# A change to a kernel

A Trainium2 kernel in raw Bass. Each change is traced through the code before it is run; then its result is given, and at the end why.

## The inputs

From the reference program:

~~~python
D_MODEL = 1024
BATCH = 1
SEQ = 1024
DEPTH = 2
S5_WIDTH = D_MODEL // 2
S5_GROUP = 16
S5_GROUPS = S5_WIDTH // S5_GROUP
S5_STATE = 64
ATTN_HEADS = 8
HEAD_DIM = 64
ATTN_WIDTH = ATTN_HEADS * HEAD_DIM
IDX_HEADS = 8
IDX_DIM = 64
TOPK_MAX = 256
Q_BLOCK = 128
ROPE_THETA = 500000.0
ROPE_DIM = HEAD_DIM // 4
MIX_WIDTH = S5_WIDTH + ATTN_WIDTH
IN_SPLITS = (S5_WIDTH, ATTN_WIDTH, HEAD_DIM, HEAD_DIM, IDX_HEADS * IDX_DIM, IDX_DIM, IDX_HEADS)
IN_WIDTH = sum(IN_SPLITS)
POOL_WINDOWS = (2, 4, 8, 16)
POOL_GROUP = D_MODEL // len(POOL_WINDOWS)
N_EXPERTS = 64
TOP_K = 8
N_EXPERT_GROUPS = 8
TOPK_GROUPS = 4
EXPERT_DIM = 256
SHARED_DIM = 256
ROUTED_SCALE = 2.5
ROW_BLOCK = 128
N_EVEN = (DEPTH + 1) // 2
N_ODD = DEPTH // 2
EPS = 1e-6
kernel_name = 'hybrid_s5_dsa_pool_moe_trunk'
~~~

The reference program's inputs, by name, type and shape:

~~~text
x: float32 [1, 1024, 1024]
c: float32 [1, 1024]
positions: int32 [1, 1024]
mix_norm_g: float32 [2, 1024]
mix_mod_w: float32 [2, 1024, 3072]
mix_mod_b: float32 [2, 3072]
ffn_norm_g: float32 [2, 1024]
ffn_mod_w: float32 [2, 1024, 3072]
ffn_mod_b: float32 [2, 3072]
hyb_w_in: float32 [1, 1024, 1736]
hyb_w_out: float32 [1, 1024, 1024]
s5_lambda_re: float32 [1, 32, 64]
s5_lambda_im: float32 [1, 32, 64]
s5_log_dt: float32 [1, 32]
s5_b_re: float32 [1, 32, 64, 16]
s5_b_im: float32 [1, 32, 64, 16]
s5_c_re: float32 [1, 32, 16, 64]
s5_c_im: float32 [1, 32, 16, 64]
s5_d: float32 [1, 32, 16]
s5_glu_w: float32 [1, 32, 16, 16]
s5_glu_b: float32 [1, 32, 16]
attn_q_norm_g: float32 [1, 64]
attn_k_norm_g: float32 [1, 64]
pool_w: float32 [1, 4, 256, 256]
pool_scale: float32 [1, 1024]
router_w: float32 [2, 1024, 64]
router_bias: float32 [2, 64]
exp_w_gate: float32 [2, 64, 1024, 256]
exp_w_up: float32 [2, 64, 1024, 256]
exp_w_down: float32 [2, 64, 256, 1024]
sh_w_gate: float32 [2, 1024, 256]
sh_w_up: float32 [2, 1024, 256]
sh_w_down: float32 [2, 256, 1024]
~~~

## The kernel

This version passes the check below. Parts that the changes do not touch are left out, as marked.

~~~python
from contextlib import ExitStack, nullcontext
import numpy as np
import concourse.bass as bass
from concourse import mybir
F32 = mybir.dt.float32
BF16 = mybir.dt.bfloat16
F32R = mybir.dt.float32r
I32 = mybir.dt.int32
U32 = mybir.dt.uint32
ALU = mybir.AluOpType
ACT = mybir.ActivationFunctionType
AX = mybir.AxisListType.X
P = 128
D = 1024
SEQ = 1024
TILES = SEQ // P
# ... lines 17 to 20 left out
CHUNKS = SEQ // CH
HALF_G = GROUPS // 2
HEADS, HD = 8, 64
TOPK = 256
# ... lines 25 to 29 left out
E, TK, F = 64, 8, 256
BLOCKS = 128
LOOKED = BLOCKS + 2
SURE = SEQ * TK // P
# ... lines 34 to 38 left out
def constants():
    i = np.arange(P)
    parts = {
# ... lines 42 to 44 left out
        "causal": np.where(i[None, :] <= i[:, None], 0.0, NEG),
# ... lines 46 to 48 left out
        "padrow": i[:, None] + SEQ + 1.0,
# ... lines 50 to 53 left out
    for name, a in parts.items():
        at[name] = (n, n + a.shape[1])
        n += a.shape[1]
        cols.append(a.astype(np.float32))
# ... lines 58 to 74 left out
class Chain:
    def __init__(self, eng, sem):
        self.eng, self.sem, self.n = eng, sem, 0
    def step(self, ins):
        self.n += 1
        ins.then_inc(self.sem, 1)
        self.eng.wait_ge(self.sem, self.n)
# ... lines 82 to 85 left out
class Core:
    def __init__(self, nc, ctx, ap):
        self.nc, self.ctx, self.ap = nc, ctx, ap
# ... lines 89 to 96 left out
        self.x_rows = nc.dram_tensor("x_rows", (SEQ, D), F32).ap()
        self.h_rows = nc.dram_tensor("h_rows", (SEQ + P, D), F32).ap()
        self.moe_acc = [nc.dram_tensor(f"moe_acc{i}", (SEQ + P, D), F32).ap() for i in range(2)]
    def sb(self, name, shape, dt=F32, ctx=None):
        return (ctx or self.ctx).enter_context(self.nc.sbuf_tensor(name, shape, dt))
# ... lines 102 to 105 left out
    def sem(self, name):
        self.sems.append(self.nc.alloc_semaphore(name))
# ... lines 108 to 112 left out
    def c(self, name):
        a, b = AT[name]
        return self.cst[:, a:b]
# ... lines 116 to 119 left out
def load_and_modulate(k):
    nc, ap = k.nc, k.ap
    RING = 4
    with ExitStack() as ctx:
# ... lines 124 to 126 left out
        bias = k.sb("mod_bias", [1, 3 * D], ctx=ctx)
        gain = k.sb("mod_gain", [1, D], ctx=ctx)
        row = k.sb("mod_row", [1, 3 * D], ctx=ctx)
        total = [k.ps(f"mod_total{i}", [P, 512], ctx=ctx) for i in range(6)]
# ... lines 131 to 135 left out
        with nc.Block() as block:
            @block.sync
            def _(sp):
                sp.dma_start(c_col[:], ap["c"][0].rearrange("(p k) -> p k", k=KS)).then_inc(small_in, 16)
                sp.dma_start(k.cst[:], ap["const"]).then_inc(small_in, 16)
                sp.dma_start(bias[:], ap["mix_mod_b"][0].unsqueeze(0)).then_inc(small_in, 16)
# ... lines 142 to 157 left out
            def _(dve):
# ... lines 159 to 161 left out
                for s in range(KS):
                    dve.wait_ge(w_in[s % RING], 16 * (s // RING + 1))
                    c = k.c_silu[:, s:s + 1]
                    if s == 0:
                        ins = nc.vector.tensor_scalar(acc[:], ring[:, s % RING, :], c, None, ALU.mult)
                    else:
                        dve.wait_ge(w_used, s)
                        ins = nc.vector.scalar_tensor_tensor(acc[:], ring[:, s % RING, :], c, acc[:], ALU.mult, ALU.add)
                    ins.then_inc(w_used, 1)
                dve.wait_ge(summed, 1)
                for i, (src, dst) in enumerate([(0, 1), (1, 0), (2, 2)]):
                    for h in range(2):
                        lo = src * D + h * 512
                        ins = nc.vector.tensor_tensor(row[:, dst * D + h * 512:dst * D + h * 512 + 512],
                                                      total[2 * src + h][0:1, :], bias[:, lo:lo + 512], ALU.add)
                ch.step(ins)
# ... lines 178 to 180 left out
            def _(pe):
                pe.wait_ge(chain, 1)
                pe.wait_ge(w_used, KS)
                for i in range(6):
                    mm = nc.tensor.matmul(total[i][0:1, :], k.ones[:], acc[:, 512 * i:512 * i + 512],
                                          start=True, stop=True)
                mm.then_inc(summed, 1)
def normalise(k, m, h_out, name, permuted, hT=None, rows_out=False, extra=None):
    nc = k.nc
    with ExitStack() as ctx:
# ... lines 191 to 194 left out
        own = None if h_out is not None else k.sb(name + "_h", [P, 2, D], ctx=ctx)
# ... lines 196 to 201 left out
        def h(i):
            return h_out[:, i, :] if h_out is not None else own[:, i % 2, :]
# ... lines 204 to 287 left out
def route(k, layer, hT, routes, name):
    nc, ap = k.nc, k.ap
    TE = TILES * E
    with ExitStack() as ctx:
        w = k.sb(name + "_w", [P, KS, E], ctx=ctx)
        bias = k.sb(name + "_bias", [P, E], ctx=ctx)
# ... lines 294 to 298 left out
        top8 = k.sb(name + "_top8", [P, TILES, TK], ctx=ctx)
        total = k.sb(name + "_total", [P, TILES], ctx=ctx)
# ... lines 301 to 327 left out
        with nc.Block() as block:
            @block.sync
            def _(sp):
                sp.dma_start(w[:], ap["router_w"][layer].rearrange("(p s) e -> p s e", s=KS)).then_inc(w_in, 16)
                sp.dma_start(bias[:], spread(ap["router_bias"][layer])).then_inc(w_in, 16)
# ... lines 333 to 364 left out
            def _(dve):
# ... lines 366 to 370 left out
                ch.step(v.tensor_copy(before16[:], k.c("before")))
                dve.wait_ge(w_in, 32)
                dve.wait_ge(scored, 1)
                ch.step(v.tensor_tensor(grid(sel), grid(score), bias[:].unsqueeze(1).broadcast_to([P, TILES, E]), ALU.add))
                for n in range(64):
                    ins = v.max(best2[:, n * 8:n * 8 + 8], sel[:, n * 8:n * 8 + 8])
                ch.step(ins)
# ... lines 378 to 393 left out
                for i in range(TILES):
                    ins = v.max(top8[:, i, :], sel[:, i * E:(i + 1) * E])
                ch.step(ins)
                for i in range(TILES):
                    ins = v.match_replace(tmp[:, i * E:(i + 1) * E], top8[:, i, :], sel[:, i * E:(i + 1) * E], -3e38)
                ch.step(ins)
                ch.step(v.tensor_scalar(mask[:], tmp[:], -2e38, None, ALU.is_lt))
                ch.step(v.tensor_copy(mask16[:], grid(mask)))
                for i in range(TILES):
                    ins = v.tensor_tensor(seen16[:, i + 1, :], seen16[:, i, :], mask16[:, i, :], ALU.add)
                    if i < TILES - 1:
                        ch.step(ins)
                ins.then_inc(masked, 1)
                ch.step(v.tensor_tensor(score[:], score[:], mask[:], ALU.mult))
                ch.step(v.tensor_reduce(total[:], grid(score), AX, ALU.add))
                ch.step(v.reciprocal(total[:], total[:]))
                ch.step(v.tensor_scalar(total[:], total[:], 2.5, None, ALU.mult))
                ch.step(v.tensor_tensor(grid(score), grid(score), total[:].unsqueeze(2).broadcast_to([P, TILES, E]), ALU.mult))
# ... lines 412 to 429 left out
                for i in range(TILES):
                    ins = v.max(top8[:, i, :], tmp2[:, i * E:(i + 1) * E])
                ch.step(ins)
                for i in range(TILES):
                    keys = tmp2[:, i * E:(i + 1) * E].unsqueeze(1).broadcast_to([P, TK, E])
                    mine = top8[:, i, :].unsqueeze(2).broadcast_to([P, TK, E])
# ... lines 436 to 439 left out
                flat8 = top8[:].rearrange("p i j -> p (i j)")
# ... lines 441 to 460 left out
                for i in range(TILES):
# ... lines 462 to 469 left out
                    ins = v.tensor_tensor(hot_b[:, u, :, 1, :], blocks[:],
                                          weight8[:, lo:hi].unsqueeze(2).broadcast_to([P, TK, P]), ALU.mult)
                    ins.then_inc(hot, 1)
# ... lines 473 to 482 left out
def shared_expert(k, layer, hT, name):
    nc, ap = k.nc, k.ap
    acc = k.moe_acc[layer]
    with ExitStack() as ctx:
# ... lines 487 to 501 left out
        with nc.Block() as block:
            @block.sync
            def _(sp):
# ... lines 505 to 508 left out
                sp.dma_start(acc[SEQ:SEQ + P, :], zero[:]).then_inc(zero_out, 16)
                sp.dma_start(k.h_rows[SEQ:SEQ + P, :], zero[:]).then_inc(zero_out, 16)
# ... lines 511 to 568 left out
def experts(k, layer, routes, name):
# ... lines 570 to 573 left out
    with ExitStack() as ctx:
# ... lines 575 to 599 left out
        added, gather_set, add_set, pool_steps = (k.sem(f"{name}_{n}") for n in ("added", "gather_set", "add_set", "pool_steps"))
# ... lines 601 to 624 left out
        with nc.Block() as block:
# ... lines 626 to 662 left out
            def _(pool):
# ... lines 664 to 672 left out
                def add(b, half):
                    if not zero(b):
                        pool.wait_ge(added, 16 * b)
# ... lines 676 to 680 left out
                    pool.indirect_dma_start(out=acc, out_offset=bass.IndirectOffsetOnAxis(ap=add_at[:], axis=0),
                                            in_=y[half][:], in_offset=None, compute_op=ALU.add).then_inc(added, 16)
# ... lines 683 to 686 left out
                def step(b, half, n, sure):
                    with when(pool, b + 2, n, sure):
                        gather(b + 2, half)
                    if not zero(b):
                        after = look(pool, routes.following, b - 1, 0, E - 1)
                        with pool.If(after > 0):
                            rest_of_down(after % 2, after % STAGES, after + 1)
                        with when(pool, b - 1, n, sure):
                            add(b - 1, 1 - half)
# ... lines 696 to 699 left out
                pool.wait_ge(added, 16 * n)
# ... lines 701 to 741 left out
                def step(b, half, n, sure):
                    with when(pe, b, n, sure):
                        gate_up(b)
                    if not zero(b):
                        number = look(pe, routes.number, b - 1, 1, E)
                        at = (number + 1) % 2
                    with when(pe, b + 1, n, sure):
                        turn_rows(b + 1, 1 - half)
                    if not zero(b):
                        with when(pe, b - 1, n, sure):
                            down(b - 1, 1 - half, 0, number, at)
                    with when(pe, b, n, sure):
                        turn_hidden(b)
                    if not zero(b):
                        with when(pe, b - 1, n, sure):
                            down(b - 1, 1 - half, 1, number, at)
# ... lines 758 to 760 left out
            def _(act):
# ... lines 762 to 773 left out
                def y_back(b, half):
                    act.wait_ge(y_done, 2 * b + 1)
                    if not isinstance(b, int) or b >= 2:
                        act.wait_ge(added, 16 * (b - 1))
# ... lines 778 to 788 left out
                def step(b, half, n, sure):
                    after = look(act, routes.following, b, 0, E - 1)
                    after_next = look(act, routes.following, b + 1, 0, E - 1)
                    with when(act, b, n, sure):
                        silu_of(b)
                    with when(act, b + 1, n, sure):
                        round_rows(b + 1)
                    if not zero(b):
                        with when(act, b - 1, n, sure):
                            y_back(b - 1, 1 - half)
                    round_gate_up(b + 1, after_next)
                    with act.If(after > 0):
                        if not zero(b):
                            act.wait_ge(y_done, 2 * b)
                        round_weights(after % 2, after % STAGES, after, 2, dn_rounded)
# ... lines 804 to 809 left out
            def _(dve):
                def rest_of_rows(b):
                    for bank in range(2):
                        dve.wait_ge(rows_rounded, 2 * b + bank + 1)
                        part = slice(4 * bank, 4 * bank + 4)
# ... lines 815 to 821 left out
                def split_hidden(b, half):
                    dve.wait_ge(hid_turned, b + 1)
                    src = ps_t[:, 0:2 * P].rearrange("p (c t) -> p c t", c=2)
                    dve.tensor_copy(hid_hi[half][:], src).then_inc(hid_rounded, 1)
                    dve.wait_ge(hid_rounded, b + 1)
                    dve.tensor_tensor(hid_lo[half][:], src, hid_hi[half][:].bitcast(F32), ALU.subtract).then_inc(hid_split, 1)
                def y_back(b, half):
                    dve.wait_ge(y_done, 2 * b + 2)
                    if not isinstance(b, int) or b >= 2:
                        dve.wait_ge(added, 16 * (b - 1))
# ... lines 832 to 842 left out
                def step(b, half, n, sure):
                    with when(dve, b, n, sure):
                        hidden_of(b)
                    with when(dve, b + 1, n, sure):
                        rest_of_rows(b + 1)
                    with when(dve, b, n, sure):
                        split_hidden(b, half)
                    if not zero(b):
                        with when(dve, b - 1, n, sure):
                            y_back(b - 1, 1 - half)
                    rests_after(b + 1)
# ... lines 854 to 892 left out
def moe_front(k, layer, m, name, routes):
    with ExitStack() as inner:
        hT = k.sb(name + "_hT", [P, KS, SEQ], ctx=inner)
# ... lines 896 to 902 left out
def project_u(k, hT, u_rows, uT):
    nc, ap = k.nc, k.ap
    W5 = GROUPS * GH
    with ExitStack() as ctx:
# ... lines 907 to 910 left out
        with nc.Block() as block:
# ... lines 912 to 915 left out
            def _(pe):
                pe.wait_ge(w_in, 16)
                for j in range(CH):
                    if j >= 2:
                        pe.wait_ge(copied, j - 1)
                    for s in range(KS):
                        mm = pe.matmul(ps[j % 2][:], hT[:, s, j:SEQ:CH], w[:, s, :], start=(s == 0), stop=(s == KS - 1))
# ... lines 923 to 1006 left out
def s5(k, uT, rows, mixT, rotor, lam, mag):
# ... lines 1008 to 1010 left out
    with ExitStack() as ctx:
# ... lines 1012 to 1048 left out
        with nc.Block() as block:
# ... lines 1050 to 1163 left out
            def _(dve):
                ch = Chain(dve, chain)
                tt, ts, stt = dve.tensor_tensor, dve.tensor_scalar, dve.scalar_tensor_tensor
                T, B = slice(0, NS), slice(NS, P)
# ... lines 1168 to 1219 left out
                def half_tables(hf):
                    gsl = slice(hf * G, (hf + 1) * G)
# ... lines 1222 to 1227 left out
                    for j in range(CH + 1):
                        sel = slice(j, j + 1)
# ... lines 1230 to 1232 left out
                        ins = dve.tensor_tensor(t9[:, j], one(cc, 1), pj(3), ALU.mult)
                    ch.step(ins)
                    for j in range(CH + 1):
                        ins = dve.tensor_tensor(wbuf[:, :, 7 + j, :], wbuf[:, :, 7 + j, :], t9[:, j], ALU.add)
                    ch.step(ins)
                    for j in range(CH):
# ... lines 1239 to 1241 left out
                        ins = dve.tensor_tensor(t9[:, j], one(bb, 1), pj(1), ALU.mult)
                    ch.step(ins)
                    for j in range(CH):
                        ins = dve.tensor_tensor(vrev[:, :, 7 - j, :], vrev[:, :, 7 - j, :], t9[:, j], ALU.add)
                    ch.step(ins)
# ... lines 1247 to 1254 left out
                for q in range(NQ):
# ... lines 1256 to 1259 left out
                    gl = slice(4 * (q % 4), 4 * (q % 4) + 4)
                    gg = slice(4 * q, 4 * q + 4)
# ... lines 1262 to 1267 left out
                    src = bank[0][:].rearrange("p (g n) -> p g n", g=4)
                    dve.tensor_copy(m3[:, 0], src)
                    dve.tensor_copy(m3[:, 1, :, 0:NS], src[:, :, NS:P])
                    dve.tensor_copy(m3[:, 1, :, NS:P], src[:, :, 0:NS]).then_inc(m3_back, 1)
# ... lines 1272 to 1278 left out
                    for g in range(4):
                        ins = dve.tensor_tensor_scan(z[:, g, :], mag[:, 1, 4 * q + g:4 * q + g + 1].broadcast_to([P, CHUNKS]),
                                                     zt[:, g, :], 0.0, ALU.mult, ALU.add)
                    ins.then_inc(z_done, 1)
# ... lines 1283 to 1306 left out
NORMED = HEADS * HD + HD
AT_V, AT_QI, AT_KI, AT_WI = NORMED, NORMED + HD, NORMED + HD + HEADS * HD, NORMED + 2 * HD + HEADS * HD
def project_rest(k, hT, qT, kT, v_rows, w_rows):
    nc, ap = k.nc, k.ap
    widths = (512, 512, QKV - 1024)
    with ExitStack() as ctx:
# ... lines 1313 to 1316 left out
        stat = k.sb("p_stat", [P, 3, HEADS + 1], ctx=ctx)
        turn = k.sb("p_turn", [P, 4, 2, HEADS + 1, ROPE], ctx=ctx)
# ... lines 1319 to 1323 left out
        with nc.Block() as block:
            @block.sync
            def _(sp):
                sp.dma_start(w[:], ap["hyb_w_in"][0][:, 512:512 + QKV].rearrange("(p s) n -> p s n", s=KS)).then_inc(w_in, 16)
                for h in range(HEADS):
                    sp.dma_start(gains[:, h * HD:(h + 1) * HD], spread(ap["attn_q_norm_g"][0])).then_inc(gains_in, 16)
                sp.dma_start(gains[:, HEADS * HD:], spread(ap["attn_k_norm_g"][0])).then_inc(gains_in, 16)
            @block.tensor
            def _(pe):
                pe.wait_ge(w_in, 16)
                def turn_line(i):
# ... lines 1335 to 1338 left out
                    src = line[i % 2]
                    for b in range(2):
                        for j in range(4):
                            pe.transpose(ps_t[b][:, j * P:(j + 1) * P], src[:, b * 640 + j * P:b * 640 + (j + 1) * P],
                                         k.c("ident"))
                        mm = pe.transpose(ps_t[2][:, b * P:(b + 1) * P], src[:, b * 640 + 512:b * 640 + 640], k.c("ident"))
                    mm.then_inc(turned, 1)
                for i in range(TILES):
                    if i:
                        pe.wait_ge(line_a, i)
                        pe.wait_ge(line_v, i)
                    for n, width in enumerate(widths):
                        for s in range(KS):
                            mm = pe.matmul(ps[n][:, 0:width], hT[:, s, i * P:(i + 1) * P],
                                           w[:, s, 512 * n:512 * n + width], start=(s == 0), stop=(s == KS - 1))
                    mm.then_inc(done, 1)
                    if i:
                        turn_line(i - 1)
                turn_line(TILES - 1)
            @block.scalar
            def _(act):
                def back(i):
                    act.wait_ge(turned, i + 1)
                    act.copy(qT[:, 0, :, i * P:(i + 1) * P], ps_t[0][:].rearrange("p (j t) -> p j t", j=4))
                    act.copy(kT[:, :, i * P:(i + 1) * P], ps_t[2][:, 0:2 * P].rearrange("p (j t) -> p j t", j=2)
                             ).then_inc(back_a, 1)
                for i in range(TILES):
                    act.wait_ge(done, i + 1)
                    if i >= 2:
                        act.wait_ge(turned, i - 1)
                    act.copy(line[i % 2][:, 0:512], ps[0][:])
                    act.copy(line[i % 2][:, 512:1024], ps[1][:]).then_inc(line_a, 1)
                    act.wait_ge(line_a, i + 1)
                    if i:
                        act.wait_ge(mean_done, i)
                    act.activation(square[:], line[i % 2][:, 0:NORMED], ACT.Square).then_inc(squared, 1)
                    act.wait_ge(mean_done, i + 1)
                    act.activation(stat[:, 2, :], stat[:, 1, :], ACT.Sqrt).then_inc(root_done, 1)
                    if i:
                        back(i - 1)
                back(TILES - 1)
            @block.vector
            def _(dve):
                ch = Chain(dve, chain)
                tt = dve.tensor_tensor
                def back(i):
                    dve.wait_ge(turned, i + 1)
                    dve.tensor_copy(qT[:, 1, :, i * P:(i + 1) * P], ps_t[1][:].rearrange("p (j t) -> p j t", j=4)
                                    ).then_inc(back_v, 1)
                dve.wait_ge(gains_in, 16 * (HEADS + 1))
                for i in range(TILES):
                    src = line[i % 2]
                    dve.wait_ge(done, i + 1)
                    if i >= 2:
                        dve.wait_ge(turned, i - 1)
                    dve.tensor_copy(src[:, 1024:QKV], ps[2][:, 0:QKV - 1024]).then_inc(line_v, 1)
                    dve.wait_ge(line_v, i + 1)
                    dve.wait_ge(line_a, i + 1)
                    ch.step(dve.tensor_copy(v_rows[:, i, :], src[:, AT_V:AT_V + HD]))
                    ch.step(dve.tensor_scalar(w_rows[:, i, :], src[:, AT_WI:AT_WI + HEADS], float(HEADS) ** -0.5, None,
                                              ALU.mult))
                    dve.wait_ge(squared, i + 1)
                    if i:
                        dve.wait_ge(root_done, i)
                    ch.step(dve.tensor_reduce(stat[:, 0, :], square[:].rearrange("p (h n) -> p h n", n=HD), AX, ALU.add))
                    dve.tensor_scalar(stat[:, 1, :], stat[:, 0, :], 1.0 / HD, EPS, ALU.mult, ALU.add).then_inc(mean_done, 1)
                    dve.wait_ge(root_done, i + 1)
                    ch.step(dve.reciprocal(stat[:, 0, :], stat[:, 2, :]))
                    heads = src[:, 0:NORMED].rearrange("p (h n) -> p h n", n=HD)
                    ch.step(tt(heads, heads, stat[:, 0, :].unsqueeze(2).broadcast_to([P, HEADS + 1, HD]), ALU.mult))
                    ch.step(tt(src[:, 0:NORMED], src[:, 0:NORMED], gains[:], ALU.mult))
                    rot = src[:].rearrange("p (b h n) -> p b h n", b=2, n=HD)[:, :, 0:HEADS + 1, :]
                    wave = lambda a: k.cos_sin[:, a, i, :].unsqueeze(1).unsqueeze(1).broadcast_to([P, 2, HEADS + 1, ROPE])
                    x1, x2 = rot[:, :, :, 0:ROPE], rot[:, :, :, ROPE:2 * ROPE]
                    tt(turn[:, 0], x1, wave(0), ALU.mult)
                    tt(turn[:, 1], x2, wave(1), ALU.mult)
                    tt(turn[:, 2], x1, wave(1), ALU.mult)
                    ch.step(tt(turn[:, 3], x2, wave(0), ALU.mult))
                    tt(x1, turn[:, 0], turn[:, 1], ALU.subtract)
                    ch.step(tt(x2, turn[:, 2], turn[:, 3], ALU.add))
                    dve.tensor_copy(src[:, AT_V:AT_V + HD], src[:, AT_V - HD:AT_V])
                    dve.tensor_copy(src[:, AT_WI:AT_WI + HD], src[:, AT_KI:AT_KI + HD]).then_inc(line_done, 1)
                    if i:
                        back(i - 1)
                back(TILES - 1)
def attention(k, qT, kT, v_rows, w_rows, mixT, w_ring):
    nc = k.nc
# ... lines 1426 to 1439 stand in the diff
        score = [k.sb(f"a_score{i}", [P, SEQ], ctx=ctx) for i in range(2)]
        prob = [k.sb(f"a_prob{i}", [P, SEQ], ctx=ctx) for i in range(2)]
        probT = [k.sb(f"a_probT{i}", [P, SEQ], ctx=ctx) for i in range(2)]
        stat = k.sb("a_stat", [P, 4, 2], ctx=ctx)
        out = k.sb("a_out", [P, HEADS * HD], ctx=ctx)
        ps_s = [k.ps(f"a_ps_s{i}", [P, 1024], ctx=ctx) for i in range(2)]
        ps_t = k.ps("a_ps_t", [P, 1024], ctx=ctx)
        ps_o = [k.ps(f"a_ps_o{i}", [P, 512], ctx=ctx) for i in range(2)]
        ps_m = ps_o[1]
        index_done, att_done, relu_done, added = (k.sem(f"a_{n}") for n in ("index_done", "att_done", "relu_done", "added"))
        scored, max_done, exp_done, turned, back = (k.sem(f"a_{n}") for n in ("scored", "max", "exp", "turned", "back"))
        inv_done, pv_done, out_done, out_turned, mixed = (k.sem(f"a_{n}") for n in
                                                         ("inv", "pv", "out", "out_turned", "mixed"))
        chain = k.sem("a_chain")
        mod_acc = k.sb("a_mod_acc", [P, 3, 3 * D], ctx=ctx)
        FOLDS = 3 * 6
        w_in, w_used = [k.sem(f"a_w_in{i}") for i in range(2)], k.sem("a_w_used")
        w_scaled, folded, raw_copied, raw_out = (k.sem(f"a_{n}") for n in ("w_scaled", "folded", "raw_copied", "raw_out"))
        with nc.Block() as block:
            @block.sync
            def _(sp):
                for n in range(3 * KS):
                    if n >= 2:
                        sp.wait_ge(w_used, n - 1)
                    sp.dma_start(w_ring[:, n % 2, :], mod_weights(k.ap, 1 + n // KS)[n % KS]).then_inc(w_in[n % 2], 16)
                for m in range(3):
                    sp.wait_ge(raw_copied, 6 * (m + 1))
                    sp.dma_start(k.mod_raw[m].unsqueeze(0), w_ring[0:1, m % 2, :]).then_inc(raw_out, 16)
                sp.wait_ge(raw_out, 3 * 16)
            @block.gpsimd
            def _(pool):
                for n in range(3 * KS):
                    acc, w = mod_acc[:, n // KS, :], w_ring[:, n % 2, :]
                    s = n % KS
                    pool.wait_ge(w_in[n % 2], 16 * (n // 2 + 1))
                    pool.tensor_scalar(w if s else acc, w, k.c_silu[:, s:s + 1], None, ALU.mult).then_inc(w_scaled, 1)
                    pool.wait_ge(w_scaled, n + 1)
                    if s:
                        pool.tensor_tensor(acc, acc, w, ALU.add).then_inc(w_used, 1)
                    else:
                        pool.sem_inc(w_used, 1)
                    pool.wait_ge(w_used, n + 1)
            @block.tensor
            def _(pe):
                def scores(n):
                    i, h, indexer = jobs[n]
                    nk = P * (i + 1)
                    if n >= 2:
                        last = jobs[n - 2]
                        if last[2]:
                            pe.wait_ge(relu_done, index_of[last] + 1)
                        else:
                            pe.wait_ge(scored, att_of[last] + 1)
                    half = slice((h % 2) * HD, (h % 2) * HD + HD)
                    which = 1 if indexer else 0
                    for lo in range(0, nk, 512):
                        hi = min(nk, lo + 512)
                        mm = pe.matmul(ps_s[n % 2][:, lo:hi], qT[half, which, h // 2, i * P:(i + 1) * P],
                                       kT[half, which, lo:hi], start=True, stop=True)
                    mm.then_inc(index_done if indexer else att_done, 1)
                def values(n):
                    a = att_of[jobs[n]]
                    i, h, _ = jobs[n]
                    pe.wait_ge(exp_done, a + 1)
                    if a:
                        pe.wait_ge(back, a)
                    for j in range(i + 1):
                        mm = pe.transpose(ps_t[:, j * P:(j + 1) * P], prob[a % 2][:, j * P:(j + 1) * P], k.c("ident"))
                    mm.then_inc(turned, 1)
                    pe.wait_ge(back, a + 1)
                    if a >= 2:
                        pe.wait_ge(out_done, a - 1)
                    if h == 1 and i:
                        pe.wait_ge(mixed, i)
                    for j in range(i + 1):
                        mm = pe.matmul(ps_o[a % 2][:, 0:HD], probT[a % 2][:, j * P:(j + 1) * P],
                                       v_rows[:, j, :], start=(j == 0), stop=(j == i))
                    mm.then_inc(pv_done, 1)
                    if h == HEADS - 1:
                        pe.wait_ge(out_done, a + 1)
                        for j in range(4):
                            mm = pe.transpose(ps_m[:, j * P:(j + 1) * P], out[:, j * P:(j + 1) * P], k.c("ident"))
                        mm.then_inc(out_turned, 1)
                def fold():
                    pe.wait_ge(w_used, 3 * KS)
                    pe.wait_ge(back, HEADS * (TILES - 1))
                    for n in range(FOLDS):
                        if n >= 2:
                            pe.wait_ge(raw_copied, n - 1)
                        pe.matmul(ps_t[0:1, n % 2 * 512:n % 2 * 512 + 512], k.ones[:],
                                  mod_acc[:, n // 6, n % 6 * 512:n % 6 * 512 + 512], start=True, stop=True
                                  ).then_inc(folded, 1)
                scores(0)
# ... lines 1533 to 1542 stand in the diff
                    i, h, indexer = job
                    nk = P * (i + 1)
                    if indexer:
                        a = index_of[job]
                        act.wait_ge(index_done, a + 1)
                        if a >= 2:
                            act.wait_ge(added, a - 1)
                        act.activation(relu[a % 2][:, 0:nk], ps_s[n % 2][:, 0:nk], ACT.Relu, scale=float(HD) ** -0.5
                                       ).then_inc(relu_done, 1)
                        continue
                    a = att_of[job]
                    if (i, h) == (TILES - 1, 0):
                        for n_fold in range(FOLDS):
                            act.wait_ge(folded, n_fold + 1)
                            if n_fold == 12:
                                act.wait_ge(raw_out, 32)
                            act.copy(w_ring[0:1, n_fold // 6 % 2, n_fold % 6 * 512:n_fold % 6 * 512 + 512],
                                     ps_t[0:1, n_fold % 2 * 512:n_fold % 2 * 512 + 512]).then_inc(raw_copied, 1)
                    act.wait_ge(max_done, a + 1)
                    if a >= 2:
                        act.wait_ge(turned, a - 1)
                    act.activation(prob[a % 2][:, 0:nk], score[a % 2][:, 0:nk], ACT.Exp, bias=stat[:, 1, a % 2:a % 2 + 1],
                                   accum_out=stat[:, 2, a % 2:a % 2 + 1]).then_inc(exp_done, 1)
                    act.wait_ge(turned, a + 1)
                    if a >= 2:
                        act.wait_ge(pv_done, a - 1)
                    act.copy(probT[a % 2][:, 0:nk], ps_t[:, 0:nk]).then_inc(back, 1)
            @block.vector
            def _(dve):
                ch = Chain(dve, chain)
                def finish(a):
                    i, h = a // HEADS, a % HEADS
                    dve.wait_ge(exp_done, a + 1)
                    dve.reciprocal(stat[:, 3, a % 2:a % 2 + 1], stat[:, 2, a % 2:a % 2 + 1]).then_inc(inv_done, 1)
                    dve.wait_ge(inv_done, a + 1)
                    dve.wait_ge(pv_done, a + 1)
                    if h == 0 and i:
                        dve.wait_ge(out_turned, i)
                    dve.tensor_scalar(out[:, h * HD:(h + 1) * HD], ps_o[a % 2][:, 0:HD],
                                      stat[:, 3, a % 2:a % 2 + 1], None, ALU.mult).then_inc(out_done, 1)
                    if h == HEADS - 1:
# ... lines 1584 to 1615 stand in the diff
                        dve.wait_ge(att_done, a + 1)
                        if a >= 2:
                            dve.wait_ge(exp_done, a - 1)
                        dve.tensor_tensor_reduce(score[a % 2][:, 0:nk], ps_s[n % 2][:, 0:nk], bias[:, 0:nk],
                                                 float(HD) ** -0.5, -3e38, ALU.add, ALU.max, stat[:, 0, a % 2:a % 2 + 1]
                                                 ).then_inc(scored, 1)
# ... lines 1622 to 1630 stand in the diff
        w = k.sb("o_w", [P, KS, D], ctx=ctx)
        gate = k.sb("o_gate", [P, D], ctx=ctx)
        part = k.sb("o_part", [P, 2, D], ctx=ctx)
        raw = k.sb("o_raw", [P, 3, 3, 8], ctx=ctx)
        bias = k.sb("o_bias", [P, 3, 3, 8], ctx=ctx)
        gain = k.sb("o_gain", [P, 3, 8], ctx=ctx)
        ps = [k.ps(f"o_ps{i}", [P, 1024], ctx=ctx) for i in range(2)]
        w_in, done, gated_done, x_done = (k.sem(f"o_{n}") for n in ("w_in", "done", "gated", "x_done"))
        small_in, x_in, rows_done, rows_out, chain = (k.sem(f"o_{n}") for n in
                                                      ("small_in", "x_in", "rows_done", "rows_out", "chain"))
        with nc.Block() as block:
            @block.sync
            def _(sp):
                with nc.allow_non_contiguous_dma(reason="modulation rows, eight columns a partition"):
                    for m in range(3):
                        which, layer = MOD_SOURCES[m + 1]
                        sp.dma_start(raw[:, m], k.mod_raw[m].rearrange("(j p c) -> p j c", j=3, c=8)).then_inc(small_in, 16)
                        sp.dma_start(bias[:, m], ap[which + "_mod_b"][layer].rearrange("(j p c) -> p j c", j=3, c=8)
                                     ).then_inc(small_in, 16)
                        sp.dma_start(gain[:, m], ap[which + "_norm_g"][layer].rearrange("(p c) -> p c", c=8)
                                     ).then_inc(small_in, 16)
                sp.dma_start(w[:], ap["hyb_w_out"][0].rearrange("(s p) n -> p s n", p=P)).then_inc(w_in, 16)
                sp.dma_start(gate[:], spread(k.mod[0, 2])).then_inc(w_in, 16)
                sp.dma_start(k.x[:], ap["x"][0].rearrange("(i p) d -> p i d", p=P)).then_inc(x_in, 16)
                sp.wait_ge(rows_done, 1)
                with nc.allow_non_contiguous_dma(reason="modulation rows, eight columns a partition"):
                    for src, dst in ((1, 0), (0, 1), (2, 2)):
                        for m in range(3):
                            sp.dma_start(k.mod[m + 1, dst].rearrange("(p c) -> p c", c=8), raw[:, m, src, :]
                                         ).then_inc(rows_out, 16)
                sp.wait_ge(rows_out, 9 * 16)
            @block.tensor
            def _(pe):
                pe.wait_ge(w_in, 32)
                for i in range(TILES):
                    if i >= 2:
                        pe.wait_ge(gated_done, i - 1)
                    for n in range(2):
                        for s in range(KS):
                            mix = mix_ssm if s < 4 else mix_att
                            mm = pe.matmul(ps[i % 2][:, n * 512:(n + 1) * 512], mix[:, s % 4, i * P:(i + 1) * P],
                                           w[:, s, n * 512:(n + 1) * 512], start=(s == 0), stop=(s == KS - 1))
                    mm.then_inc(done, 1)
            @block.vector
            def _(dve):
                ch = Chain(dve, chain)
                dve.wait_ge(small_in, 9 * 16)
                ch.step(dve.tensor_tensor(raw[:], raw[:], bias[:], ALU.add))
                dve.scalar_tensor_tensor(raw[:, :, 1, :], raw[:, :, 1, :], 1.0, gain[:], ALU.add, ALU.mult
                                         ).then_inc(rows_done, 1)
                dve.wait_ge(w_in, 32)
                dve.wait_ge(x_in, 16)
                for i in range(TILES):
                    dve.wait_ge(done, i + 1)
                    dve.tensor_tensor(part[:, i % 2], ps[i % 2][:], gate[:], ALU.mult).then_inc(gated_done, 1)
                    dve.wait_ge(gated_done, i + 1)
                    dve.tensor_tensor(k.x[:, i, :], k.x[:, i, :], part[:, i % 2], ALU.add).then_inc(x_done, 1)
def pool_mixer(k, h):
    nc, ap = k.nc, k.ap
    NW = len(WINDOWS)
    with ExitStack() as ctx:
        band = k.sb("l_band", [P, NW, 3, P], ctx=ctx)
        w = k.sb("l_w", [P, NW, 2, PG], ctx=ctx)
        gate = k.sb("l_gate", [P, D], ctx=ctx)
        scale = k.sb("l_scale", [P, D], ctx=ctx)
        pooled = [k.sb(f"l_pooled{i}", [P, KS, P], ctx=ctx) for i in range(2)]
        part = k.sb("l_part", [P, 2, D], ctx=ctx)
        ps_p = [k.ps(f"l_ps_p{i}", [P, 512], ctx=ctx) for i in range(2)]
        ps_y = [k.ps(f"l_ps_y{i}", [P, 1024], ctx=ctx) for i in range(2)]
        loaded, scaled, pool_done, pool_a, pool_v = (k.sem(f"l_{n}") for n in
                                                     ("loaded", "scaled", "pool_done", "pool_a", "pool_v"))
        done, gated_done, x_done = (k.sem(f"l_{n}") for n in ("done", "gated", "x_done"))
        with nc.Block() as block:
            @block.sync
            def _(sp):
                sp.dma_start(band[:].rearrange("p a b c -> p (a b c)"), ap["band"]).then_inc(loaded, 16)
                sp.dma_start(w[:].rearrange("p g c n -> p (g c) n"),
                             ap["pool_w"][0].rearrange("g (c p) n -> p (g c) n", p=P)).then_inc(loaded, 16)
                sp.dma_start(gate[:], spread(k.mod[2, 2])).then_inc(loaded, 16)
                sp.dma_start(scale[:], spread(ap["pool_scale"][0])).then_inc(loaded, 16)
            @block.tensor
            def _(pe):
                pe.wait_ge(loaded, 64)
                def pool(i):
# ... lines 1715 to 1717 left out
                    for s in range(KS):
                        out = ps_p[s // 4][:, (s % 4) * P:(s % 4 + 1) * P]
                        cols = slice(s * P, (s + 1) * P)
# ... lines 1721 to 1763 left out
def hybrid_layer(k, ctx):
    uT = k.sb("uT", [P, GROUPS, CHUNKS], ctx=ctx)
    mix_ssm = k.sb("mix_ssm", [P, 4, SEQ], ctx=ctx)
    mix_att = uT[:].rearrange("p g c -> p (g c)").rearrange("p (s t) -> p s t", s=4)
    with ExitStack() as inner:
        hT = k.sb("hT", [P, KS, SEQ], ctx=inner)
# ... lines 1770 to 1781 left out
        w_rows = k.sb("w_rows", [P, TILES, HEADS], ctx=inner)
        qT = k.sb("qT", [P, 2, 4, SEQ], ctx=inner)
        kT = k.sb("kT", [P, 2, SEQ], ctx=inner)
        project_rest(k, hT, qT, kT, v_rows, w_rows)
        w_ring = hT[:].rearrange("p s t -> p (s t)")[:, 0:6 * D].rearrange("p (r n) -> p r n", r=2)
        attention(k, qT, kT, v_rows, w_rows, mix_att, w_ring)
# ... lines 1788 to 1819 left out
def kernel(**inputs):
# ... lines 1821 to 1828 left out
    out = nc.dram_tensor("out_x", (1, SEQ, D), F32, kind="ExternalOutput").ap()
# ... lines 1830 to 1832 left out
~~~

## The check

Each version is built for the chip and then run in the instruction-level simulator with its race detector on. The run must end, and the outputs must be finite and agree with the reference within bounds. A version can fail by a data race, a semaphore race, a deadlock, NaN or inf, wrong values, a read of memory that it has not written, or a refusal by the build. The simulator fills memory that was never written with NaN and refuses most reads of bytes that still belong to an earlier tile.

## Change 1, to the kernel above

~~~diff
--- before.py
+++ after.py
@@ -1426,14 +1426,15 @@
     FREE_TILES = TOPK // P
     jobs = []
     for i in range(TILES):
-        if i >= FREE_TILES:
-            jobs += [(i, h, True) for h in range(HEADS)]
-        jobs += [(i, h, False) for h in range(HEADS)]
+        for h in range(HEADS):
+            jobs.append((i, h, False))
+            if FREE_TILES <= i + 2 < TILES:
+                jobs.append((i + 2, h, True))
     index_of = {j: n for n, j in enumerate([j for j in jobs if j[2]])}
     att_of = {j: n for n, j in enumerate([j for j in jobs if not j[2]])}
     with ExitStack() as ctx:
         relu = [k.sb(f"a_relu{i}", [P, SEQ], ctx=ctx) for i in range(2)]
-        total = k.sb("a_total", [P, SEQ], ctx=ctx)
+        total = [k.sb(f"a_total{i}", [P, SEQ], ctx=ctx) for i in range(2)]
         work = k.sb("a_work", [P, SEQ], ctx=ctx)
         top8 = k.sb("a_top8", [P, 8], ctx=ctx)
         bias = k.sb("a_bias", [P, SEQ], ctx=ctx)
@@ -1533,10 +1534,10 @@
                 for n in range(len(jobs)):
                     if n + 1 < len(jobs):
                         scores(n + 1)
-                        if jobs[n + 1] == (TILES - 1, 0, False):
-                            fold()
                     if not jobs[n][2]:
                         values(n)
+                    if jobs[n] == (TILES - 2, HEADS - 1, False):
+                        fold()
             @block.scalar
             def _(act):
                 for n, job in enumerate(jobs):
@@ -1584,32 +1585,37 @@
                         dve.wait_ge(out_turned, i + 1)
                         dve.tensor_copy(mixT[:, :, i * P:(i + 1) * P], ps_m[:].rearrange("p (j t) -> p j t", j=4)
                                         ).then_inc(mixed, 1)
-                for i in range(TILES):
+                def weigh(i, h):
                     nk = P * (i + 1)
-                    own = slice(i * P, nk)
+                    a = index_of[(i, h, True)]
+                    dve.wait_ge(relu_done, a + 1)
+                    w, t = w_rows[:, i, h:h + 1], total[i % 2][:, 0:nk]
+                    if h == 0:
+                        ins = dve.tensor_scalar(t, relu[a % 2][:, 0:nk], w, None, ALU.mult)
+                    else:
+                        ins = dve.scalar_tensor_tensor(t, relu[a % 2][:, 0:nk], w, t, ALU.mult, ALU.add)
+                    ins.then_inc(added, 1)
+                    dve.wait_ge(added, a + 1)
+                def search(i, r):
+                    nk = P * (i + 1)
+                    t = total[i % 2]
+                    if r == 0:
+                        ch.step(dve.tensor_tensor(t[:, i * P:nk], t[:, i * P:nk], k.c("causal"), ALU.add))
+                    src = work if r else t
+                    ch.step(dve.max(top8[:], src[:, 0:nk]))
+                    ch.step(dve.match_replace(work[:, 0:nk], top8[:], src[:, 0:nk], -3e38))
+                def set_bias(i):
+                    nk = P * (i + 1)
                     if i < FREE_TILES:
                         if i:
                             ch.step(dve.memset(bias[:, 0:i * P], 0.0))
-                        ch.step(dve.tensor_scalar(bias[:, own], k.c("causal"), 8.0, None, ALU.mult))
+                        ch.step(dve.tensor_scalar(bias[:, i * P:nk], k.c("causal"), 8.0, None, ALU.mult))
                     else:
-                        for h in range(HEADS):
-                            a = index_of[(i, h, True)]
-                            dve.wait_ge(relu_done, a + 1)
-                            w = w_rows[:, i, h:h + 1]
-                            if h == 0:
-                                ins = dve.tensor_scalar(total[:, 0:nk], relu[a % 2][:, 0:nk], w, None, ALU.mult)
-                            else:
-                                ins = dve.scalar_tensor_tensor(total[:, 0:nk], relu[a % 2][:, 0:nk], w, total[:, 0:nk],
-                                                               ALU.mult, ALU.add)
-                            ins.then_inc(added, 1)
-                            dve.wait_ge(added, a + 1)
-                        ch.step(dve.tensor_tensor(total[:, own], total[:, own], k.c("causal"), ALU.add))
-                        src = total
-                        for _ in range(TOPK // 8):
-                            ch.step(dve.max(top8[:], src[:, 0:nk]))
-                            ch.step(dve.match_replace(work[:, 0:nk], top8[:], src[:, 0:nk], -3e38))
-                            src = work
                         ch.step(dve.tensor_scalar(bias[:, 0:nk], work[:, 0:nk], -2e38, 8.0 * NEG, ALU.is_gt, ALU.mult))
+                ROUNDS = TOPK // 8 // HEADS
+                set_bias(0)
+                for i in range(TILES):
+                    nk = P * (i + 1)
                     for h in range(HEADS):
                         a = att_of[(i, h, False)]
                         n = jobs.index((i, h, False))
@@ -1622,9 +1628,16 @@
                         dve.wait_ge(scored, a + 1)
                         dve.tensor_scalar(stat[:, 1, a % 2:a % 2 + 1], stat[:, 0, a % 2:a % 2 + 1], -1.0, None, ALU.mult
                                           ).then_inc(max_done, 1)
-                        if h:
+                        if a:
                             finish(a - 1)
-                    finish(a)
+                        if FREE_TILES <= i + 1 < TILES:
+                            for r in range(ROUNDS * h, ROUNDS * (h + 1)):
+                                search(i + 1, r)
+                        if FREE_TILES <= i + 2 < TILES:
+                            weigh(i + 2, h)
+                    if i + 1 < TILES:
+                        set_bias(i + 1)
+                finish(a)
 def hybrid_out(k, mix_ssm, mix_att):
     nc, ap = k.nc, k.ap
     with ExitStack() as ctx:
~~~

### Trace

1. The diff, hunk by hunk.
 - Hunk 1: `jobs` becomes interleaved. For each `(i, h)` it holds `(i, h, False)` and then, when `2 <= i + 2 < 8`, `(i + 2, h, True)`. This changes the parity that picks `ps_s[n % 2]`. `total` becomes two SBUF tiles of `[P, SEQ]`.
 - Hunk 2: `fold()` moves from after the scores of `(7, 0)` to after `values` of `(6, 7)`. It touches `ps_t`, `mod_acc`, `folded`, `raw_copied`.
 - Hunk 3: the vector work is split into `weigh`, `search` and `set_bias`, touching `relu`, `total`, `work`, `top8`, `bias`, `added`, `chain`.
 - Hunk 4: `if h: finish(a - 1)` becomes `if a: finish(a - 1)`. `search(i + 1, r)` and `weigh(i + 2, h)` follow each head, `set_bias(i + 1)` follows each tile, and `finish(a)` runs once at the end.

2. Job numbers. For i = 0..5 each tile gives 16 jobs: attention at even n, indexer at odd n. Tiles 6 and 7 give 8 attention jobs each. The total is 96 + 16 = 112, of which 64 are attention and 48 indexer. First trips: n=0 `(0,0,F)`, n=1 `(2,0,T)`, n=2 `(0,1,F)`. End of tile 0: n=14 `(0,7,F)` with a=7, n=15 `(2,7,T)`, n=16 `(1,0,F)` with a=8. End of tile 6: n=103 `(6,7,F)`, n=104 `(7,0,F)`. `values` and `finish` read only `att_of` numbers, and those keep the order i*8+h.

3. Space. `total` adds 4096 bytes a partition. The allocations in left-out lines of `Core` and `hybrid_layer` prevent a total, so none is claimed. PSUM is unchanged: `ps_s` 4 banks, `ps_t` 2, `ps_o` 2, 8 in all.

4. First trips across the engines. PE issues `scores(0)` and `scores(1)`, then `values(0)` waits `exp_done` 1. DVE at a=0 passes `att_done` 1, raises `scored` and `max_done`, skips `finish`, and in `weigh(2, 0)` waits `relu_done` 1. ACT does the exponential, waits `turned` 1, copies `probT`, raises `back`, and then takes job 1 with `index_done` 1 and raises `relu_done`. PE meanwhile raises `turned` before it waits `back` 1. No cycle arises here. At n=1 PE issues `scores(2)` after `scored` 1, which gives `att_done` 2.
 DVE at a=1 passes `att_done` 2, runs `finish(0)` on `exp_done` 1 and `pv_done` 1, and raises `out_done` to 1. PE in `values` for a=2 waits `out_done` 1, already satisfied by that step. The first heads run.

5. Does one `total` tile get overwritten while it is searched? During tile i, `search(i + 1)` uses `total[(i + 1) % 2]` and `weigh(i + 2)` uses `total[i % 2]`. At i=1: search reads `total[0]` (tile 2, weighed during i=0) and weigh writes `total[1]` (tile 3). The tiles differ. `ROUNDS` = 256 // 8 // 8 = 4, so r runs 0..31 over the eight heads, matching the former 32 rounds. At r=0 `src` is `t`, so `work` is written by `match_replace` before r=1 reads it. Each step goes through `ch.step`, which waits for completion. This closes.

6. Is `bias` rewritten under a reader? `set_bias(i + 1)` follows all heads of tile i, and each read of `bias` is followed by `dve.wait_ge(scored, a + 1)`. Closed by that line. The relu ring: ACT waits `added` a-1 before reusing `relu[a % 2]`, and `weigh` raises `added` in indexer order. This closes too.

7. The tile boundary. `finish(a)` no longer runs at the end of a tile. Who needs it there? In `values`, for the last head:
 `if h == HEADS - 1:` / `pe.wait_ge(out_done, a + 1)`.
 For a=7 this is `out_done >= 8`. The increments of `out_done` come only from `finish`: `...ALU.mult).then_inc(out_done, 1)`, once per call. Calls 0..6 give 7; the eighth is `finish(7)`.

8. When does DVE reach `finish(7)`? With `if a: finish(a - 1)` it is called in the trip a=8, `(1, 0)`. Before it, that trip executes `dve.wait_ge(att_done, a + 1)`, that is `att_done >= 9`. The ninth increment comes from the scores of `(1, 0, False)`, which is n=16.

9. When does PE issue `scores(16)`? The loop calls `scores(n + 1)` and then `values(n)`. In trip n=14 it issues `scores(15)`, the indexer job `(2, 7, True)`, and then enters `values(14)` with a=7. `scores(16)` belongs to trip n=15, after `values(14)` returns. The wait `out_done >= 8` stands ahead of it in the PE stream. The reorder window that the Trainium skill's TensorE page describes pulls only LDWEIGHTS ahead; the matmuls stay in program order, so the increment attached to the last score matmul cannot come early.

10. Is there another way out of the pair? Up to that point PE has everything: `exp_done` 8 comes from ACT after `max_done` 8, raised by DVE at a=7; `turned` 8 and `back` 8 follow; `out_done >= 6` is met; `pv_done` 8 is raised. DVE at a=7 runs `finish(6)` and `weigh(2, 7)`. For that, `relu_done` 8 needs `index_done` 8 from `scores(15)`, issued before `values(14)`, so this passes. `set_bias(1)` needs only `chain`. DVE then stops at `att_done >= 9` while the count is 8, and PE stops at `out_done >= 8` while the count is 7. ACT stops on `max_done >= 9`. No other engine raises either semaphore. The cycle is closed whatever the timing.

11. Did the old order avoid it? There `finish(a)` followed the head loop of the same tile, before the next `att_done` wait, so `out_done` 8 did not depend on a later score. The change removed that property and also put an indexer job between `(i, 7)` and `(i + 1, 0)`, which removes the look-ahead score. At i=6 the look-ahead job is `(7, 0, False)`, so `scores(104)` comes before `values(103)` and that boundary alone would not block.

12. `fold()`, briefly. After `values(103)` it waits `back` 56, which is the count of tiles 0..6. ACT copies the folded banks before it takes the `max_done` wait of a=56, and `values` for a=56 waits `exp_done` 57 before it overwrites `ps_t`. This closes but is never reached.

13. Weighing. Steps 4 to 6 show no earlier race or unwritten read up to a=7. The finding of steps 7 to 10 holds on every schedule: at the end of tile 0 PE waits for `finish(7)`, and DVE waits for the score that PE issues after that wait. The forecast is a deadlock in `attention`. The only earlier possibility is a space refusal from 4 KiB of growth, which the printed lines cannot support.

Verdict before the run: it deadlocks (chance of passing: 2 in 100).

### Result

The version deadlocked.

~~~text
DeadlockException: Deadlock detected!
simulate(): machine quiescent with 21 timeline(s) still parked — deadlock:
  Core 0: DVE waits for PE, PE waits for DVE.
  The program has branches, so an instruction said to be still to come may never run.
  Core 0: DVE is stuck at I-4938 (EventSemaphore, just before kernel.py:1625): a_att_done (Sem173) is 8 and must be >= 9. PE I-3154 (Matmult, kernel.py:1498) would add 1, but comes 4 instructions after I-3149, where PE is stuck; 55 more instructions would add to it.
  Core 0: PE is stuck at I-3149 (Matmult, kernel.py:1522): a_out (Sem183) is 7 and must be >= 8. DVE I-4946 (TensorScalarPtr, kernel.py:1582) would add 1, but comes 6 instructions after I-4938, where DVE is stuck; 56 more instructions would add to it.
  Core 0: ACT is stuck at I-4340 (EventSemaphore, just before kernel.py:1565): a_max (Sem177) is 8 and must be 
~~~

## Trying a fix

Steps 7 to 10 found this: DVE's a_att_done 8 against 9 (line 1625) and PE's a_out 7 against 8 (line 1522) are their two waits, and ACT's a_max, cut after 8, only follows. The repair must run `finish(7)` before the next tile's first `att_done` wait.

~~~diff
--- before.py
+++ after.py
@@ -1629,5 +1629,5 @@
                         dve.tensor_scalar(stat[:, 1, a % 2:a % 2 + 1], stat[:, 0, a % 2:a % 2 + 1], -1.0, None, ALU.mult
                                           ).then_inc(max_done, 1)
-                        if a:
+                        if h:
                             finish(a - 1)
                         if FREE_TILES <= i + 1 < TILES:
@@ -1636,7 +1636,7 @@
                         if FREE_TILES <= i + 2 < TILES:
                             weigh(i + 2, h)
+                    finish(a)
                     if i + 1 < TILES:
                         set_bias(i + 1)
-                finish(a)
 def hybrid_out(k, mix_ssm, mix_att):
     nc, ap = k.nc, k.ap
~~~

`finish(a)` at each tile's end needs from the other engines only `exp_done`, `pv_done` and then `out_turned`, none of which waits for a score that needs a later DVE step, so all eight boundaries close. Each head still finishes once, 64 in all, and the interleaved search stays. No tile or semaphore is added, and the build already fitted. The remaining risk is a race or wrong value in later tiles or in the moved `fold()`, which the deadlock hid; the counts there agree. Chance of passing: 91 in 100.

The patched version passed the check.

The pass confirms that the wait cycle is gone and that the moved `fold()` and later tiles meet the check; the patched version was not run on a chip. It cures the fault, giving up the change's deferral of a tile's last `finish` until after DVE's score step for the next tile's first head. "The repair must run `finish(7)`" first is too strong: PE could issue the next score before its `out_done` wait. "all eight boundaries" should be seven.

## Why change 1 failed

A wait that holds back an engine's later work may count only increments that do not depend on that work. The rule follows from PE's program order together with DVE's own blocking waits. Before the change, the in-tile `finish(a)` kept it at every tile's end.

A chip would hang too (not run): both waits are unsatisfiable, which the Trainium skill's page on debugging hangs lists as a kernel-level cause, and its TensorE page keeps matmuls in program order.

The trace in hindsight. The forecast was right, and steps 7 to 10 decided it. ACT parked on `max_done` also matches step 10.

Step 11 is false where it says the change "also put an indexer job between `(i, 7)` and `(i + 1, 0)`" for tiles in general. The old list already had eight indexer jobs there from i=1 on. Of the tile boundaries, the diff's job order newly places one only between tiles 0 and 1, so that is the only boundary where the look-ahead attention score is newly lost, and between tiles 6 and 7 it removes them.

Step 3 left space open because of left-out lines. The simulated run settles it, since the build completed. The patched version's pass supports the closures on `total`, `bias` and `fold()` in steps 5, 6 and 12, which the deadlock kept the first run from testing beyond tile 0.

To carry over. When a per-tile closing call is deferred into the next tile's loop, or jobs are interleaved under a one-job look-ahead, count at the tile boundary what the producer has issued when it waits for that call. Check whether the consumer needs a later item before making it.
